# A change to a kernel

A Trainium2 kernel in raw Bass. Each change is traced through the code before it is run; then its result is given, and at the end why.

## The inputs

From the reference program:

~~~python
D_MODEL = 1024
BATCH = 1
SEQ = 512
DEPTH = 2
N_MEM = 256
EPS = 1e-6
HEAD_DIM = 128
RET_HEADS = D_MODEL // (2 * HEAD_DIM)
RET_DK = HEAD_DIM
RET_DV = HEAD_DIM
RET_CHUNK = 128
ROPE_BASE = 10000.0
HG_HEADS = D_MODEL // (2 * HEAD_DIM)
HG_DK = HEAD_DIM
HG_DV = HEAD_DIM
HG_CHUNK = 64
F_FLOOR = 1e-6
DSA_HEADS = D_MODEL // HEAD_DIM
DSA_HD = HEAD_DIM
DSA_BRANCHES = ((128, 1), (512, 4), (2048, 16))
DSA_BLOCK = 128
REL_BUCKETS = 32
REL_MAX_DIST = 2048
XA_HEADS = 4
XA_HD = D_MODEL // XA_HEADS
D_FF = ((8 * D_MODEL // 3 + 127) // 128) * 128
CONV_W = 3
N_EVEN = (DEPTH + 1) // 2
N_ODD = DEPTH // 2
EV_SIZES = (RET_HEADS * RET_DK, RET_HEADS * RET_DK, RET_HEADS * RET_DV, RET_HEADS * RET_DV,
            HG_HEADS * HG_DK, HG_HEADS * HG_DK, HG_HEADS * HG_DV, HG_HEADS * HG_DV)
EV_IN = sum(EV_SIZES)
EV_OUT = RET_HEADS * RET_DV + HG_HEADS * HG_DV
OD_IN = 3 * DSA_HEADS * DSA_HD
OD_OUT = DSA_HEADS * DSA_HD
HEAD_DIM_2 = 64
D_ATTN = D_MODEL // 2
def setup_inputs(seed=0):
    out = dict(first_inputs(seed))
    for name, value in second_inputs(seed + 1).items():
        if name != "x":
            out[name + "_2"] = value
    return out
def setup_inputs(seed=0):
    import zlib
    import numpy as np
    out = dict(_drawn_inputs(seed))
    spreads = {}
    factors = {'ev_ret_norm_g': 3.48,
     'ev_hg_norm_g': 3.3,
     'od_q_norm_g': 8.0,
     'od_k_norm_g': 8.0,
     'xa_norm_g': 8.0,
     'xa_mem_norm_g': 6.813,
     'xa_q_norm_g': 8.0,
     'xa_k_norm_g': 8.0,
     'ffn_conv_b': 4.454,
     'q_norm_g_2': 21.444,
     'k_norm_g_2': 8.0,
     'norm_ffn_g_2': 3.242,
     'pool_scale_2': 3.101}
    for name, (base, spread) in spreads.items():
        noise = np.random.default_rng([zlib.crc32(name.encode()), seed]).standard_normal(out[name].shape)
        drawn = base * np.exp(spread * noise) if base else spread * noise
        out[name] = jnp.asarray(drawn.astype(out[name].dtype))
    for name, factor in factors.items():
        out[name] = (out[name] * factor).astype(out[name].dtype)
    return out
~~~

## The kernel

This version passes the check below. Parts that the changes do not touch are left out, as marked.

~~~python
import contextlib
import math
import numpy as np
import concourse.bass as bass
from concourse import mybir
F32 = mybir.dt.float32
F32R = mybir.dt.float32r
I32 = mybir.dt.int32
ALU = mybir.AluOpType
ACT = mybir.ActivationFunctionType
AX = mybir.AxisListType
P = 128
S = 512
M = 256
D = 1024
KT = D // P
ST = S // P
# ... lines 18 to 21 left out
UNIT = 2048
# ... lines 23 to 47 left out
PV_LAG = 5
HG_BLOCK = 4
# ... lines 50 to 56 stand in the diff
    half = P // 2
    inv = (1.0 / (np.float32(10000.0) ** (np.arange(half, dtype=np.float32) / half))).astype(np.float32)
# ... lines 59 to 93 left out
        self.base, self.off = 0, 0
# ... lines 95 to 105 left out
        self.eng, self.sem = eng, chain_sem
        self.job = Pos()
        self.unit = Pos()
# ... lines 109 to 117 left out
        self.lay = Pos()
# ... lines 119 to 127 left out
    def link(self, ins):
        ins.then_inc(self.sem, 1)
        self.chain.off += 1
        self.eng.wait_ge(self.sem, self.chain.v)
    @contextlib.contextmanager
    def repeat(self, n, **per):
        before = {k: (pos.base, pos.off) for k, pos in self.all.items()}
# ... lines 135 to 139 left out
        for k, (base, off) in before.items():
# ... lines 141 to 145 left out
        before = {k: (pos.base, pos.off) for k, pos in self.all.items()}
# ... lines 147 to 153 left out
def program(nc, a, out, scratch):
    ctx = contextlib.ExitStack()
    with ctx:
        WS_T = 44
        base = (nc.sbuf_base + 31) // 32 * 32
        ws = ctx.enter_context(nc.sbuf_tensor("ws", [P, WS_T, S], F32))
        assert nc.sbuf_base - base == WS_T * S * 4
        wsr = nc.alloc_sbuf_tensor_at("wsr", [P, WS_T, S], F32R, offset=base)
        def sb(name, shape, dt=F32):
            return ctx.enter_context(nc.sbuf_tensor(name, shape, dt))
        def sem(name):
            return ctx.enter_context(nc.semaphore(name))
        x = sb("x", [P, KT, S])
        hH = sb("hH", [P, KT, S], F32R)
        hL = sb("hL", [P, KT, S], F32R)
# ... lines 169 to 178 left out
        hmask_at = nc.sbuf_base - 6 * P * 4
        rbt = hmask[:, 0:4, :].rearrange("p a b -> p (a b)")
# ... lines 181 to 192 left out
        rsb = sb("rsb", [P, 32])
        gqk = sb("gqk", [P, 6])
        lbt = sb("lbt", [P, 24])
        mxt = sb("mxt", [P, 4])
        den = sb("den", [P, 4])
# ... lines 198 to 205 stand in the diff
        st = psS[:, 0, 0:64]
        QR, KR, V0, RG, SD, GQ, KEY, CUM, GI, GG, DEC, RST = 0, 4, 8, 12, 16, 19, 23, 27, 31, 35, 39, 43
# ... lines 208 to 214 left out
        FQ, FK, FV, FP, CDEC, FNC, FPT, CX, CB, CC, PX_, PINV, PL = 0, 4, 8, 12, 42, 16, 24, 32, 34, 36, 38, 40, 42
# ... lines 216 to 225 left out
        for half in (8, 16, 32, 64, 128):
# ... lines 227 to 247 left out
        job_done, job_free, piece_done = sem("job_done"), sem("job_free"), sem("piece_done")
# ... lines 249 to 267 left out
        b_done, b_read = sem("b_done"), sem("b_read")
        rv_done, os_ready = sem("rv_done"), sem("os_ready")
# ... lines 270 to 275 stand in the diff
        ln_in, ln_ready, scan_ready = sem("ln_in"), sem("ln_ready"), sem("scan_ready")
        he_exp, hz_ready, hs_done, hm_ready, hc_ready = (sem("he_exp"), sem("hz_ready"), sem("hs_done"),
# ... lines 278 to 285 left out
        pooled_done = sem("pooled_done")
# ... lines 287 to 296 left out
        def col2(name, i, n=1):
            o = P2[name][0] + i
            return pc[:, o:o + n]
        LAYER = dict(job=JOBS_2, unit=UNITS_2, sq=12, stat=6, bc=6, row=32, rw=16, sm=2, hd=FT // 2, piece=8,
                     lay=1, ar=14, mg=8, mh=4, pv=4)
        block = ctx.enter_context(nc.Block())
        @block.sync
        def _(sp):
            half = UNIT // 2
# ... lines 306 to 309 left out
            sp.dma_start(raw[:, 0, 0:half], a["units"][0][:, 0:half]).then_inc(half_in, 16)
            load_x(1)
            sp.dma_start(raw[:, 0, half:UNIT], a["units"][0][:, half:UNIT]).then_inc(raw_in[0], 16)
# ... lines 313 to 347 left out
        def _(pe):
# ... lines 349 to 351 left out
            def take_job():
                pe.wait_ge(job_free, c.job.v + 1)
            def end_job(mm):
                mm.then_inc(job_done, 1)
                c.job.off += 1
# ... lines 357 to 389 left out
            def stats(kind, m, ntt=ST, npairs=4, st=st, added=None):
                if m == 0:
                    wait(pe, ms_ready, c.stat.v)
                if added is None:
                    pe.wait_ge(sq_ready, c.sq.v + 1)
                else:
                    pe.wait_ge(pair_ready, added)
                for tt in range(ntt):
                    for t in range(2 if added is None else 1):
                        lhs = sq[:, c.sq.p, t, tt * P:tt * P + P]
                        if kind == "all":
                            mm = pe.matmul(st[:, tt:tt + 1], lhs, ones[:, 0:1],
                                           start=(m == 0 and t == 0 and tt == 0),
                                           stop=(m == npairs - 1 and t == 1), skip_group_check=True)
                        elif kind == "pair":
                            col = m * ntt + tt
                            mm = pe.matmul(st[:, col:col + 1], lhs, ones[:, 0:1], start=(t == 0),
                                           stop=(t == 1 or added is not None))
                        elif kind == "tile":
                            col = (2 * m + t) * ntt + tt
                            mm = pe.matmul(st[:, col:col + 1], lhs, ones[:, 0:1], start=True, stop=True)
                        else:
                            col = ((2 * m + t) * ntt + tt) * 2
                            mm = pe.matmul(st[:, col:col + 2], lhs, halves[:, 0:2], start=True, stop=True)
                mm.then_inc(sq_used, 1)
                c.sq.off += 1
                if m == npairs - 1:
                    c.stat.off += 1
# ... lines 418 to 427 left out
            def spread(w=S, o=None, pair=False):
                pe.wait_ge(cols_ready, c.bc.v + 1)
                if o is None:
                    o = psT[:, c.bc.p, :]
                for tt in range(w // P):
                    if pair:
                        col = wide[:, c.bc.p, tt * P:tt * P + P]
                    else:
                        col = wide[:, c.bc.p, tt:tt + 1].to_broadcast([P, P])
                    mm = pe.transpose(o[:, tt * P:tt * P + P], col, ident[:])
                mm.then_inc(rb_ready, 1)
                c.bc.off += 1
# ... lines 440 to 452 left out
            def residual(op, pieces=None, mem=False, operand=None, begun=None, final=False):
                for jj in range(4):
# ... lines 455 to 473 left out
                    if mem and jj == 0:
                        for m in range(4):
# ... lines 476 to 482 stand in the diff
                    pe.wait_ge(rl_ready, c.rw.v + k + 1)
                    if k == KT - 1:
                        total()
# ... lines 486 to 491 stand in the diff
                    end_job(two_tiles(h_op, range(KT), operand=first))
                    c.unit.off += 1
# ... lines 494 to 499 stand in the diff
                pe.wait_ge(ms_ready, keys_read + 2)
# ... lines 501 to 570 left out
            for l in range(2):
                if l == 0:
# ... lines 573 to 636 left out
                    for lev in range(8):
                        for h in range(4):
# ... lines 639 to 646 left out
                            k_, q_ = ws[:, (ZB if lev == 0 else KEY) + h, :], ws[:, ZA + h, :]
# ... lines 648 to 715 left out
                else:
# ... lines 717 to 770 left out
                    def score(r):
                        h, qt = r // ST, r % ST
                        return pe.matmul(psS[:, r % 2, 0:(qt + 1) * P], ws[:, OQ + h, qt * P:qt * P + P],
                                         ws[:, OK + h, 0:(qt + 1) * P], start=True, stop=True)
                    pe.wait_ge(kv_ready, c.lay.v + 1)
                    pe.wait_ge(ms_ready, c.stat.v)
                    for s_ in range(32 + PV_LAG):
# ... lines 778 to 790 left out
                        if r >= 0:
                            h, qt = r // ST, r % ST
# ... lines 793 to 828 left out
                def score(r):
                    h, qt = r // ST, r % ST
# ... lines 831 to 841 left out
                def last_values(s_):
# ... lines 843 to 846 left out
                    if 2 <= s_ <= 5:
# ... lines 848 to 851 left out
                        if s_ == 5:
                            end_job(mm)
                            c.unit.off += 1
                attention(16, lambda r: 2, lambda r: ws[:, XP + r % 4, 0:M], score, pv, 1, p_exp, l, keys_read,
                          last_values)
# ... lines 857 to 872 stand in the diff
                                    k == 0, k == KT - 1, swap=True)
                    return mm
                take_unit()
# ... lines 876 to 882 stand in the diff
                spread(o=psT[:, 1, :], pair=True)
# ... lines 884 to 896 left out
                def value_quarter(tt):
# ... lines 898 to 901 left out
                    mm = token(tt, G[:, c.job.p * 2, (tt % 2) * 256:(tt % 2) * 256 + 256])
                    if tt % 2 == 1:
                        end_job(mm)
                    if tt == 3:
                        c.unit.off += 1
                def key_norm():
                    pe.wait_ge(ms_ready, c.stat.v)
                    spread(o=G[:, 3, :], pair=True)
                def fill(s_):
                    if 12 <= s_ < 16:
                        value_quarter(s_ % 4)
                    elif s_ < 36:
                        quarter(s_ % 4)
                    if s_ == 5:
                        pe.wait_ge(job_free, before + 2)
                        stats("half", 0, npairs=1, st=G[:, 3, :])
                    elif s_ == 9:
                        key_norm()
                    elif s_ == 11:
                        pe.wait_ge(kn_read, (c.lay.v - 2) * 2 - 1)
                        key_norm()
                    elif s_ == 13:
                        pe.wait_ge(pv_free, c.pv.v + 1)
                        stats("half", 0, npairs=1, st=G[:, 1, :])
                def score(r):
                    h, qt = fox_row(r)
                    lo = 64 * (h % 2)
                    return pe.matmul(psS[:, r % 2, 0:(qt + 1) * P],
                                     ws[lo:lo + 64, FQ + h // 2, qt * P:qt * P + P],
                                     ws[lo:lo + 64, FK + h // 2, 0:(qt + 1) * P], start=True, stop=True)
                def pv_pair(r):
                    qt = fox_row(r)[1]
                    for kt in range(qt + 1):
                        for h in (fox_row(r)[0], fox_row(r + 1)[0]):
                            lo = 64 * (h % 2)
                            mm = pe.matmul(G[lo:lo + 64, (h // 2) % 2 * 2 + 1, qt * P:qt * P + P],
                                           ws[:, FV + kt, h * 64:h * 64 + 64], fpt[:, h % 2, kt, qt * P:qt * P + P],
                                           start=(kt == 0), stop=(kt == qt))
# ... lines 940 to 945 stand in the diff
                        if d == 4:
                            pe.wait_ge(kv_ready, c.lay.v + 1)
                        elif d == 8:
                            pe.wait_ge(kn_read, (c.lay.v - 2) * 2)
# ... lines 950 to 966 left out
                    if r >= 0:
                        pe.wait_ge(pt_ready, c.row.v + (r + 2))
                        if r == 8:
                            pe.wait_ge(kn_read, (c.lay.v - 2) * 2)
# ... lines 971 to 980 left out
                c.lay.off += 1
                for n in range(2):
                    pe.wait_ge(pv_free, c.pv.v - 1 + n)
# ... lines 984 to 990 stand in the diff
                        o = 2 * jj + t
                        dst = G[:, c.job.p * 2 + t, :] if bank is None else bank[:, t, :]
                        mm = passes(dst, (KT + o) * P, (KT + o + 1) * P, pd_op, o // 4, slice(0, S), True, True)
                    if bank is None:
                        end_job(mm)
                    else:
                        mm.then_inc(pooled_done, 1)
# ... lines 998 to 1000 left out
                pe.wait_ge(cvl_ready, c.lay.v - 3)
# ... lines 1002 to 1023 left out
        def _(act):
            c = Counts(act, act_chain)
            activation = nc.scalar.activation
            def split(done=job_done, count=None):
                g = c.unit
                act.wait_ge(raw_in[g.p], (g.base + (g.off - g.p)) * 8 + 16)
                if count is not None:
                    act.wait_ge(done, count)
                activation(wH[:, g.p, :], raw[:, g.p, :], ACT.Copy).then_inc(wh_ready, 1)
                g.off += 1
            def step(read=None, unit=True):
                act.wait_ge(job_done, c.job.v + 1)
                g = G[:, c.job.p * 2:c.job.p * 2 + 2, :]
                if read:
                    read(g)
                c.job.off += 1
                if unit:
                    split(job_done, c.job.v)
            def square(src, w=S):
# ... lines 1043 to 1045 left out
            def store(dst, func):
                def read(g):
                    activation(dst, g, func).then_inc(act_read, 1)
                    c.ar.off += 1
                return read
            def heads(oH, w=S, src=None):
                for k in range(len(oH)):
                    act.wait_ge(tn_ready, c.nrm.v + 1)
                    activation(oH[k], src(k) if src else tn[:, k % 2, 0:w], ACT.Copy).then_inc(nh_ready, 1)
                    c.nrm.off += 1
            h_tiles = [hH[:, k, :] for k in range(KT)]
            def residual(pieces=False, mem=None, gain=None, begun=False, final=False):
# ... lines 1058 to 1061 left out
                for jj in range(4):
# ... lines 1063 to 1075 left out
                    if gain:
                        for k in (2 * jj, 2 * jj + 1):
                            activation(hH[:, k, :], x[:, k, :], ACT.Identity, scale=gain(k)).then_inc(rh_ready, 1)
# ... lines 1079 to 1107 left out
            def copy_rows(pt, at=lambda r: (r // ST, r % ST), n=None):
                def copy(r):
                    h, qt = at(r)
# ... lines 1111 to 1114 left out
            def ffn(l, gain, final=False):
                def pair_step(i):
# ... lines 1117 to 1131 left out
                    activation(aH[:, bass.ds(i * 2, 2), :], sq[:, 1], ACT.Copy).then_inc(ffn_h, 1)
# ... lines 1133 to 1139 left out
            half = UNIT // 2
            def chunk(m):
                act.wait_ge(x_in[m], 16)
                for k in (2 * m, 2 * m + 1):
                    activation(hH[:, k, :], x[:, k, :], ACT.Identity, scale=col1(0, "mix", k)).then_inc(rh_ready, 1)
# ... lines 1145 to 1150 left out
            activation(wH[:, 0, 0:half], raw[:, 0, 0:half], ACT.Copy).then_inc(w0_round, 1)
# ... lines 1152 to 1155 left out
            activation(wH[:, 0, half:UNIT], raw[:, 0, half:UNIT], ACT.Copy).then_inc(wh_ready, 1)
# ... lines 1157 to 1165 left out
            def bias_exps():
# ... lines 1167 to 1173 left out
                act.dma_start(scratch.rearrange("h (p w) -> h p w", w=E_W + 1)[:, :, 0:E_W],
                              bs.unsqueeze(1).to_broadcast([8, P, E_W])).then_inc(bias_out, 16)
# ... lines 1176 to 1178 left out
            for l in range(2):
# ... lines 1180 to 1227 left out
                else:
# ... lines 1229 to 1240 left out
                    def head_out(h):
                        act.wait_ge(pv_done, c.pv.v + h + 1)
                        activation(wsr[:, OQ + h, :], G[:, 1 + 2 * (h % 2), :], ACT.Copy).then_inc(pvh_ready, 1)
# ... lines 1244 to 1280 left out
                def between(s_):
                    if s_ == 7:
                        c.job.off += 1
                    split(job_done, c.job.v)
# ... lines 1285 to 1287 left out
                ffn(l, (lambda k: col1(1, "mix", k)) if l == 0 else (lambda k: col2("mix", k)))
            for l in c.layers(2, chain=2, **LAYER):
                act.dma_start(ws[:, PINV:PINV + 2, :], a["pool_inv"].rearrange("p (a b) -> p a b", b=S))\
                    .then_inc(pinv_in, 16)
# ... lines 1292 to 1304 stand in the diff
                    if t == 0:
                        wait(act, sq_used, c.sq.v - 1)
                        activation(sq[:, c.sq.p, 0, :], G[:, c.job.p * 2, :], ACT.Square).then_inc(act_read, 1)
                        c.ar.off += 1
                    else:
                        activation(sq[:, c.sq.p, 1, :], G[:, c.job.p * 2, :], ACT.Square).then_inc(sq_ready, 1)
# ... lines 1311 to 1331 left out
                def pool_heads():
                    act.wait_ge(pd_ready, (c.lay.v - 2) * 2)
                    activation(wsr[0:64, PX_:PX_ + 2, :], sq[0:64, 0], ACT.Copy)
                    activation(wsr[64:P, PX_:PX_ + 2, :], sq[64:P, 1], ACT.Copy).then_inc(pdh_ready, 1)
                copy = copy_rows(fpt, fox_row)
                def heads_out(m):
                    act.wait_ge(pv_done, c.pv.v + 1)
                    activation(wsr[:, FQ + m, :], G[:, 1 + 2 * (m % 2), :], ACT.Copy).then_inc(pvh_ready, 1)
                    c.pv.off += 1
                for d in range(16 + 3):
                    if d < 16:
                        for r in (2 * d, 2 * d + 1):
                            act.wait_ge(mx_ready, c.row.v + (r + 1))
# ... lines 1345 to 1359 left out
                def gates(first=0):
                    for jj in range(first, 4):
                        step()
                        act.wait_ge(job_free, c.job.v + 2)
# ... lines 1364 to 1370 stand in the diff
                gates()
                for jj in range(4):
# ... lines 1373 to 1384 left out
        def _(dve):
            c = Counts(dve, dve_chain)
            V = nc.vector
            def split():
                g = c.unit
                dve.wait_ge(wh_ready, g.v + 1)
                V.tensor_tensor(wL[:, g.p, :], raw[:, g.p, :], wH[:, g.p, :].bitcast(F32), ALU.subtract)\
                    .then_inc(wl_ready, 1)
                g.off += 1
# ... lines 1394 to 1402 left out
            def step(read=None, unit=True, act_too=False):
                dve.wait_ge(job_done, c.job.v + 1)
                if act_too:
                    dve.wait_ge(act_read, c.ar.v + 1)
                    c.ar.off += 1
                g = G[:, c.job.p * 2:c.job.p * 2 + 2, :]
                if read:
                    read(g)
                else:
                    dve.wait_ge(job_free, c.job.v + 2)
                    V.memset(tick[:, 0:1], 0.0).then_inc(job_free, 1)
                c.job.off += 1
                if unit:
                    split()
            def store(dst, form=lambda g: g, mul=None):
                def read(g):
                    if mul is None:
                        V.tensor_copy(dst, form(g)).then_inc(job_free, 1)
                    else:
                        V.tensor_scalar(dst, form(g), mul, None, ALU.mult).then_inc(job_free, 1)
                return read
            quarters = lambda g: g.rearrange("p a (b c) -> p (a b) c", c=256)
            def squared(m, read):
                def both(g):
                    dve.wait_ge(sq_ready, c.sq.v + (m + 1))
                    read(g)
                return both
            def rstd(pairs, cols, count):
                c.sq.off += pairs
                dve.wait_ge(sq_used, c.sq.v)
                V.tensor_scalar(ms[:, 0:cols], st[:, 0:cols], 1.0 / count, EPS, ALU.mult, ALU.add).then_inc(ms_ready, 1)
                c.stat.off += 1
                dve.wait_ge(rs_ready, c.stat.v)
            def fold(m):
                a_, b_ = (c.sq.off + m) % 2, (c.sq.off + m + 1) % 2
                if m:
# ... lines 1439 to 1441 left out
                    V.tensor_tensor(sq[:, a_], sq[:, a_], sq[:, b_], ALU.add).then_inc(sq_used, 1)
                if m == 3:
                    dve.wait_ge(sq_used, c.sq.v + 3)
                    V.tensor_tensor(sq[:, a_, 0, :], sq[:, a_, 0, :], sq[:, a_, 1, :], ALU.add).then_inc(sum_ready, 1)
# ... lines 1446 to 1450 left out
            def rstd_raw(pairs, dst, dup, count):
# ... lines 1452 to 1457 left out
                V.tensor_scalar(ms[:, 0:32], ms[:, 0:32], 1.0 / count, EPS, ALU.mult, ALU.add).then_inc(ms_ready, 1)
# ... lines 1459 to 1461 left out
            def rstd_part(at):
                c.sq.off += 1
                dve.wait_ge(sq_used, c.sq.v)
                over = rb2[:, 0:8].unsqueeze(1).to_broadcast([P, 2, 8])
                c.link(V.tensor_tensor(ms[:, 0:16].rearrange("p (n c) -> p n c", n=2),
                                       at[:, 0:16].rearrange("p (n c) -> p n c", n=2), over, ALU.mult))
                V.tensor_scalar(ms[:, 0:16], ms[:, 0:16], 1.0 / 64, EPS, ALU.mult, ALU.add).then_inc(ms_ready, 1)
                c.stat.off += 1
            def rstd_part_scaled(dst):
                dve.wait_ge(rs_ready, c.stat.v)
                d = dst.rearrange("p (n c) -> p n c", n=2)
                c.link(V.tensor_tensor(d, d, rbc[:, 0:8].unsqueeze(1).to_broadcast([P, 2, 8]), ALU.mult))
# ... lines 1474 to 1487 left out
            def columns(first, n=ST):
                wait(dve, rb_ready, c.bc.v - 1)
                V.tensor_copy(wide[:, c.bc.p, 0:n], rsb[:, first:first + n]).then_inc(cols_ready, 1)
                c.bc.off += 1
            def column_pairs(first):
                wait(dve, rb_ready, c.bc.v - 1)
                V.tensor_copy(wide[:, c.bc.p, :].rearrange("p (n c) -> p n c", c=64),
                              rsb[:, first:first + 8].unsqueeze(2).to_broadcast([P, 8, 64])).then_inc(cols_ready, 1)
                c.bc.off += 1
            def norm(src, gain, w=S, tiles=range(KT)):
                dve.wait_ge(rb_ready, c.bc.v)
                bank = (c.bc.off - 1) % 2
# ... lines 1500 to 1504 left out
            def half_step(read, unit=False):
                dve.wait_ge(job_done, c.job.v + 1)
                read(G[:, c.job.p * 2, :]).then_inc(job_free, 1)
# ... lines 1508 to 1510 left out
            def last_tiles():
                split()
                for t in range(2):
                    dve.wait_ge(tile_done, t + 1)
                    V.tensor_tensor(x[:, 6 + t, :], x[:, 6 + t, :], G[:, c.job.p * 2 + t, :], ALU.add).then_inc(tile_out, 1)
            def residual(pieces=False, mem=None, gain=None, begun=False, final=False):
                for jj in range(4):
# ... lines 1518 to 1523 left out
                    def add(g):
# ... lines 1525 to 1653 left out
            half = UNIT // 2
# ... lines 1655 to 1658 left out
                    V.scalar_tensor_tensor(hL[:, k, :], x[:, k, :], col1(0, "mix", k), hH[:, k, :].bitcast(F32),
                                           ALU.mult, ALU.subtract).then_inc(rl_ready, 1)
# ... lines 1661 to 1686 left out
            for l in range(2):
                if l == 0:
# ... lines 1689 to 1704 left out
                    def forget(jj):
                        dve.wait_ge(act_read, c.ar.v + 1)
                        c.ar.off += 1
                        f2, k2 = ws[:, CUM + 2 * jj:CUM + 2 * jj + 2, :], ws[:, KEY + 2 * jj:KEY + 2 * jj + 2, :]
                        for t in range(2):
                            h = 2 * jj + t
                            ins = V.tensor_scalar(f2[:, t, :], f2[:, t, :], oml[:, h:h + 1], lb[:, h:h + 1],
                                                  ALU.mult, ALU.add)
                        c.link(ins)
                        c.link(V.tensor_scalar(k2, f2, -1.0, 1.0, ALU.mult, ALU.add))
                        c.link(V.tensor_scalar(f2, f2, F_FLOOR, None, ALU.max))
# ... lines 1716 to 1825 left out
                    def grow(h, half):
                        k0, q1 = blocks(ws[:, KEY + h, :], half)[0], blocks(ws[:, ZA + h, :], half)[1]
                        pair = sums[half][:, h, :].rearrange("p (n two) -> p n two", two=2)
# ... lines 1829 to 1868 left out
                else:
# ... lines 1870 to 1898 left out
                    def row(r):
                        h, qt = r // ST, r % ST
# ... lines 1901 to 1911 left out
                    def head_out(h):
                        dve.wait_ge(pvh_ready, c.pv.v + h + 1)
                        V.tensor_tensor(wsr[:, OK + h, :], G[:, 1 + 2 * (h % 2), :], wsr[:, OQ + h, :].bitcast(F32),
                                        ALU.subtract).then_inc(pv_free, 1)
# ... lines 1916 to 1948 left out
                def add_pair(j, w):
                    dve.wait_ge(sq_ready, c.sq.v + j + 1)
                    s2 = sq[:, (c.sq.off + j) % 2]
                    V.tensor_tensor(s2[:, 0, 0:w], s2[:, 0, 0:w], s2[:, 1, 0:w], ALU.add).then_inc(pair_ready, 1)
# ... lines 1953 to 1998 left out
                def between(s_):
                    if s_ == 0:
                        dve.wait_ge(rb_ready, c.bc.v)
                        key_scale(3).then_inc(last_ready, 1)
                    elif s_ == 1:
                        query_norm(2)
                    elif s_ == 2:
                        step(queries(3), unit=False)
                    elif s_ == 3:
                        query_norm(3)
                    elif s_ == 4:
                        split()
                        c.sq.off += 4
                    elif s_ == 7:
                        step(values(3), unit=False)
                    elif 8 <= s_ < 12:
                        split_part(s_ - 8)
                attention(16, xprobs, row, lambda m: wsr[:, XOH + 2 * m:XOH + 2 * m + 2, :],
                          lambda m: wsr[:, XOL + 2 * m:XOL + 2 * m + 2, :], 1, between)
                residual(gain=lambda k: col1(l, "ffn", k))
                if l == 0:
                    ffn(0, lambda k: col1(1, "mix", k))
# ... lines 2021 to 2051 stand in the diff
                column_pairs(8)
                step(tokens(ws[:, FV:FV + 4, 0:256], 2))
                dve.wait_ge(rb_ready, c.bc.v)
                V.tensor_tensor(ws[:, FK + 1, :], ws[:, FK + 1, :], psT[:, 1, :], ALU.mult).then_inc(keys_ready, 1)
                dve.wait_ge(job_free, c.job.v + 2)
                dve.wait_ge(keys_ready, c.lay.v - 1)
                V.memset(tick[:, 0:1], 0.0).then_inc(kv_ready, 1)
                probs = lambda r: ws[:, FP + r % 4, 0:(fox_row(r)[1] + 1) * P]
                def row(r):
                    h, qt = fox_row(r)
                    n = (qt + 1) * P
                    col = ((h // 2) * 4 + qt) * 2 + h % 2
                    if r in (0, 8):
                        dve.wait_ge(c_in[r // 8], (c.lay.v - 2) * 16)
# ... lines 2066 to 2070 left out
                def half(read, unit=False):
                    dve.wait_ge(job_done, c.job.v + 1)
                    read(G[:, c.job.p * 2, :]).then_inc(job_free, 1)
# ... lines 2074 to 2086 left out
                def half_values(t):
# ... lines 2088 to 2093 left out
                    half(read, unit=(t == 1))
                def half_scaled(t, dst):
                    half(lambda g: V.tensor_tensor(ws[:, dst + t, :], g, rbt, ALU.mult), unit=(t == 1))
                def half_keys(t):
                    k_ = ws[:, FK + 2 + t, :]
                    dve.wait_ge(rb_ready, c.bc.v)
                    V.tensor_tensor(k_, k_, G[:, 3, :], ALU.mult).then_inc(kn_read, 1)
                def fill(s_):
                    if s_ == 2:
                        half_raw(0, ws[:, FK + 2, :])
                    elif s_ == 4:
                        half_raw(1, ws[:, FK + 3, :])
                    elif s_ == 6:
                        rstd_part(G[:, 3, :])
                        half_raw(0, ws[:, FQ + 2, :], gqk[:, 5:6])
                    elif s_ == 8:
                        rstd_part_scaled(rsb[:, 0:16])
                        column_pairs(0)
                        half_raw(1, ws[:, FQ + 3, :], gqk[:, 5:6])
# ... lines 2113 to 2132 left out
                        n = (s_ - 30) // 2
                        half_scaled(n % 2, GATE + n // 2 * 2)
                def heads_out(m):
                    dve.wait_ge(pv_done, c.pv.v + 1)
                    dve.wait_ge(pvh_ready, c.pv.v + 1)
                    V.tensor_tensor(wsr[:, FK + m, :], G[:, 1 + 2 * (m % 2), :], wsr[:, FQ + m, :].bitcast(F32),
                                    ALU.subtract).then_inc(pv_free, 1)
                    c.pv.off += 1
                u, pa, pb = ws[:, PX_:PX_ + 2, :], sq[:, 0], sq[:, 1]
                lo, hi = slice(0, 64), slice(64, P)
                def window(dst, src, lag):
                    c.link(V.tensor_tensor(dst[:, :, lag:S], src[:, :, lag:S], src[:, :, 0:S - lag], ALU.add))
                    c.link(V.tensor_copy(dst[:, :, 0:lag], src[:, :, 0:lag]))
                def pooled(n):
                    if n == 0:
                        dve.wait_ge(pinv_in, (c.lay.v - 2) * 16)
# ... lines 2149 to 2164 left out
                def pooled_low():
                    dve.wait_ge(pdh_ready, c.lay.v - 3)
                    for t, rows in ((pa, lo), (pb, hi)):
                        ins = V.tensor_tensor(wsr[rows, PL:PL + 2, :], t[rows], wsr[rows, PX_:PX_ + 2, :].bitcast(F32),
                                              ALU.subtract)
                    ins.then_inc(pdl_ready, 1)
                for d in range(16 + 3):
                    if d == 7:
                        rstd_part(G[:, 1, :])
                    if d < 16:
                        for r in (2 * d, 2 * d + 1):
                            dve.wait_ge(s_done, c.row.v + (r + 1))
                            row(r)
                    if d < 16:
# ... lines 2179 to 2196 left out
                def pools(jj):
                    def read(g):
                        dve.wait_ge(act_read, c.ar.v + 1)
                        c.ar.off += 1
                        for t in range(2):
                            ins = V.scalar_tensor_tensor(ws[:, MG + 2 * jj + t, :], g[:, t, :], col2("ps", 2 * jj + t),
                                                         ws[:, GATE + 2 * jj + t, :], ALU.mult, ALU.mult)
# ... lines 2204 to 2212 stand in the diff
                for tap, lag in ((2, 0), (1, 1), (0, 2)):
                    for t in range(2):
                        w = col2("cw", tap * 2 + t)
# ... lines 2216 to 2222 left out
                dve.wait_ge(cvh_ready, c.lay.v - 3)
# ... lines 2224 to 2247 left out
        def _(pool):
# ... lines 2249 to 2263 left out
            def tails(oH, oL, w=S, src=None):
                for k in range(len(oH)):
                    pool.wait_ge(nh_ready, c.nrm.v + 1)
                    W.tensor_tensor(oL[k], src(k) if src else tn[:, k % 2, 0:w], oH[k].bitcast(F32), ALU.subtract).then_inc(nl_ready, 1)
# ... lines 2268 to 2274 left out
            def ffn():
                with c.repeat(FT // 2, hd=1) as i:
                    pool.wait_ge(ffn_h, c.hd.v + 1)
                    W.tensor_tensor(aL[:, bass.ds(i * 2, 2), :], sq[:, 1], aH[:, bass.ds(i * 2, 2), :].bitcast(F32),
                                    ALU.subtract).then_inc(ffn_ready, 1)
                    c.hd.off += 1
            def level_sums():
                pool.wait_ge(tn_ready, c.nrm.v + 4)
                pool.wait_ge(t4_ready, 1)
                for i, half in enumerate((8, 16, 32, 64, 128)):
                    if i:
                        pool.wait_ge(tb_ready, i)
                    pair = sums[half // 2].rearrange("p h (n two) -> p h n two", two=2)
                    W.tensor_tensor(sums[half], pair[:, :, :, 0], pair[:, :, :, 1], ALU.mult).then_inc(tb_ready, 1)
# ... lines 2289 to 2313 left out
            for l in c.layers(2, chain=CHAIN_P, job=JOBS_2, stat=6, hd=FT // 2, lay=1, mg=8, mh=4):
# ... lines 2315 to 2322 left out
                for jj in range(4):
                    pool.wait_ge(mgh_ready, c.mh.v + 1)
                    W.tensor_tensor(wsr[:, MGL + 2 * jj:MGL + 2 * jj + 2, :], ws[:, MG + 2 * jj:MG + 2 * jj + 2, :],
                                    wsr[:, MGH + 2 * jj:MGH + 2 * jj + 2, :].bitcast(F32), ALU.subtract).then_inc(mgl_ready, 1)
# ... lines 2327 to 2342 left out
def _in_units(w):
    half = w.shape[1] // 2
# ... lines 2345 to 2359 left out
        both = np.zeros((P, UNIT), np.float32)
# ... lines 2361 to 2395 left out
~~~

## The check

Each version is built for the chip and then run in the instruction-level simulator with its race detector on. The run must end, and the outputs must be finite and agree with the reference within bounds. A version can fail by a data race, a semaphore race, a deadlock, NaN or inf, wrong values, a read of memory that it has not written, or a refusal by the build. The simulator fills memory that was never written with NaN and refuses most reads of bytes that still belong to an earlier tile.

## Change 1, to the kernel above

~~~diff
--- before.py
+++ after.py
@@ -50,7 +50,7 @@
 def fox_row(r):
     return 2 * (r // 8) + r % 2, r % 8 // 2
 E_W = 640
-FW = 7 * 8 + P
+FW = 7 * 8 + 32
 CHAIN_2, CHAIN_P = 128, 0
 def tables():
     t = np.arange(S, dtype=np.float32)
@@ -198,8 +198,7 @@
         rden = sb("rden", [P, 4])
         tick = sb("tick", [P, 4])
         fwr = sb("fwr", [P, KT, 8])
-        fH = sb("fH", [P, FW], F32R)
-        fL = nc.alloc_sbuf_tensor_at("fL", [P, FW], F32R, offset=hmask_at + 4 * P * 4)
+        fG = sb("fG", [P, FW])
         G = ctx.enter_context(nc.psum_tensor("G", [P, 4, S], F32))
         psS = ctx.enter_context(nc.psum_tensor("psS", [P, 2, S], F32))
         psT = ctx.enter_context(nc.psum_tensor("psT", [P, 2, S], F32))
@@ -270,6 +269,7 @@
         rs_done, rp_ready = sem("rs_done"), sem("rp_ready")
         mean_done, xc_ready = sem("mean_done"), sem("xc_ready")
         fw_in, fw_ready, f_act, c_ready = sem("fw_in"), sem("fw_ready"), sem("f_act"), sem("c_ready")
+        f_done, f_read, f_sum = sem("f_done"), sem("f_read"), sem("f_sum")
         pv_done, pvh_ready, pv_free = sem("pv_done"), sem("pvh_ready"), sem("pv_free")
         c_out, c_in = sem("c_out"), [sem("c_in0"), sem("c_in1")]
         kn_read, k0_ready = sem("kn_read"), sem("k0_ready")
@@ -476,7 +476,7 @@
                             stats("all", m, ntt=2)
                     if mem and jj == 1:
                         spread(w=M)
-            def first_jobs(spread_out=True, halves_in=False):
+            def first_jobs(spread_out=True, halves_in=False, between=None, keys=None):
                 def first(k):
                     if halves_in and k == 4:
                         take_unit()
@@ -486,6 +486,8 @@
                 def second(k):
                     if k == 2 and spread_out:
                         spread()
+                    elif k == 4 and keys:
+                        keys()
                 if halves_in:
                     pe.wait_ge(w0_ready, 1)
                     take_job()
@@ -494,6 +496,8 @@
                 else:
                     plain(h_op, operand=first)
                 c.rw.off += 8
+                if between:
+                    between()
                 plain(h_op, operand=second)
             def attention(rows, nk, probs, score, pv, per_job, scores_read, l, keys_read, fill):
                 pe.wait_ge(kv_ready, c.lay.v + 1)
@@ -857,16 +861,14 @@
                 residual(xo_op, operand=stored(c.job.off))
                 ffn()
             for l in c.layers(2, **LAYER):
-                first_jobs()
-                stats("half", 0, npairs=1)
-                pe.wait_ge(fw_ready, c.lay.v - 2)
-                take_job()
-                for k in range(KT):
-                    for n, (w, h) in enumerate(((fH, hH), (fH, hL), (fL, hH))):
-                        mm = pe.matmul(G[:, c.job.p * 2, :], w[:, k * 8:k * 8 + P], h[:, k, :],
-                                       start=(k == 0 and n == 0), stop=(k == KT - 1 and n == 2))
-                end_job(mm)
-                stats("half", 0, npairs=1)
+                def forget_gates():
+                    pe.wait_ge(fw_ready, c.lay.v - 2)
+                    for k in range(KT):
+                        g = 32 * (k % 4)
+                        mm = pe.matmul(psS[g:g + 32, 1, :], fG[:, k * 8:k * 8 + 32], x[:, k, :],
+                                       start=k < 4, stop=k >= 4)
+                    mm.then_inc(f_done, 1)
+                first_jobs(between=forget_gates, keys=lambda: stats("half", 0, npairs=1))
                 def token(tt, o):
                     for k in range(KT):
                         mm = passes(o, k * 256, k * 256 + 256, h_op, k, slice(tt * P, tt * P + P),
@@ -876,7 +878,9 @@
                 take_job()
                 for tt in range(ST):
                     mm = token(tt, G[:, c.job.p * 2 + tt // 2, (tt % 2) * 256:(tt % 2) * 256 + 256])
-                    if tt == 1:
+                    if tt == 0:
+                        stats("half", 0, npairs=1)
+                    elif tt == 1:
                         spread(o=psT[:, 0, :], pair=True)
                 end_job(mm)
                 c.unit.off += 1
@@ -940,6 +944,7 @@
                     return mm
                 pe.wait_ge(k0_ready, c.lay.v - 2)
                 pe.wait_ge(ms_ready, c.stat.v)
+                pe.wait_ge(f_read, c.lay.v - 2)
                 before = c.job.v
                 for d in range(16 + 2):
                     if d < 16:
@@ -984,7 +989,7 @@
                     plain(h_op)
                 take_unit()
                 pe.wait_ge(pdl_ready, c.lay.v - 3)
-                for jj, bank in enumerate((None, psS, psT, None)):
+                for jj, bank in enumerate((None, None, psT, None)):
                     if bank is None:
                         take_job()
                     for t in range(2):
@@ -1292,13 +1297,12 @@
                 act.dma_start(fwr[:], a["units"][bass.ds(l * UNITS_2 + (sum(UNITS_1) + 10), 1)]
                               .rearrange("u p (k c) -> p (u k) c", c=P)[:, 0:KT, 0:8]).then_inc(fw_in, 16)
                 step(square)
-                step(square)
-                act.wait_ge(job_free, c.job.v + 3)
-                c.job.off += 1
+                act.wait_ge(f_sum, c.lay.v - 2)
                 ft = lambda n: ws[0:8, FNC + n, :]
                 c.link(activation(ft(0), ft(3), ACT.Abs, bias=fbc[:, 0:1]))
                 c.link(activation(ft(1), ft(0), ACT.Exp, scale=-1.0))
                 activation(ft(2), ft(1), ACT.Ln, bias=1.0).then_inc(f_act, 1)
+                step(square)
                 step()
                 def half_square(t):
                     act.wait_ge(job_done, c.job.v + 1)
@@ -1364,7 +1368,7 @@
                         store(ws[:, GATE + 2 * jj:GATE + 2 * jj + 2, :], ACT.Sigmoid)(
                             ws[:, GATE + 2 * jj:GATE + 2 * jj + 2, :])
                 gates(2)
-                c.job.off += 1
+                c.job.off += 2
                 step()
                 act.wait_ge(cv_ready, c.lay.v - 3)
                 activation(wsr[:, CC:CC + 2, :], ws[:, CX:CX + 2, :], ACT.Copy).then_inc(cvh_ready, 1)
@@ -2021,31 +2025,35 @@
                 else:
                     ffn(1, lambda k: col2("mix", k), lambda: second_gains(par2[:, 0:1, :], fb[:, 0:1]))
             for l in c.layers(2, chain=CHAIN_2, **LAYER):
+                dve.wait_ge(fw_in, (c.lay.v - 2) * 16)
+                V.memset(fG[:, 64:FW], 0.0)
+                V.tensor_tensor(fG[:, 0:64].rearrange("p (k c) -> p k c", c=8), fwr[:],
+                                col2("mix", 0, KT).unsqueeze(2).to_broadcast([P, KT, 8]), ALU.mult).then_inc(fw_ready, 1)
                 rstd(4, ST, D)
                 by_token(2)
                 columns(0)
-                step(squared(0, store(ws[:, FK:FK + 2, :])))
-                dve.wait_ge(fw_in, (c.lay.v - 2) * 16)
-                c.link(V.memset(fH[:, 64:FW].bitcast(F32), 0.0))
-                c.link(V.memset(fL[:, 64:FW].bitcast(F32), 0.0))
-                fw = fwr[:].rearrange("p k c -> p (k c)")
-                c.link(V.tensor_copy(fH[:, 0:64], fw))
-                V.tensor_tensor(fL[:, 0:64], fw, fH[:, 0:64].bitcast(F32), ALU.subtract).then_inc(fw_ready, 1)
-                step(squared(1, store(ws[:, FQ:FQ + 2, :], mul=gqk[:, 5:6])))
+                step(squared(0, store(ws[:, FK:FK + 2, :])), unit=False)
+                ft = lambda n: ws[0:8, FNC + n, :]
+                four = ws[0:40, FNC + 4, :]
+                dve.wait_ge(f_done, c.lay.v - 2)
+                c.link(V.tensor_copy(four, psS[64:104, 1, :]))
+                V.tensor_tensor(four, four, psS[0:40, 1, :], ALU.add).then_inc(f_read, 1)
+                dve.wait_ge(f_read, c.lay.v - 2)
+                c.link(V.tensor_copy(ft(5), ws[32:40, FNC + 4, :]))
+                c.link(V.tensor_tensor(ft(5), ft(5), ft(4), ALU.add))
+                split()
                 spread_rms()
-                rstd_part(st)
-                rstd_part_scaled(rsb[:, 0:16])
-                column_pairs(0)
-                ft = lambda n: ws[0:8, FNC + n, :]
-                def forget(g):
-                    V.tensor_tensor(ft(3), g[0:8, 0, :], rbt[0:8, :], ALU.mult).then_inc(job_free, 1)
-                step(forget, unit=False)
+                V.tensor_tensor(ft(3), ft(5), rbt[0:8, :], ALU.mult).then_inc(f_sum, 1)
                 rstd_part(st)
                 dve.wait_ge(f_act, c.lay.v - 2)
                 c.link(V.tensor_scalar(ft(3), ft(3), fbc[:, 0:1], 0.0, ALU.add, ALU.min))
                 c.link(V.tensor_tensor(ft(3), ft(2), ft(3), ALU.subtract))
                 V.tensor_tensor_scan(ws[0:8, CDEC, :], ones[0:8, 0:1].to_broadcast([8, S]), ft(3), 0.0,
                                      ALU.mult, ALU.add).then_inc(c_ready, 1)
+                rstd_part_scaled(rsb[:, 0:16])
+                column_pairs(0)
+                step(squared(0, store(ws[:, FQ:FQ + 2, :], mul=gqk[:, 5:6])))
+                rstd_part(st)
                 rstd_part_scaled(rsq[:, 0:16])
                 dve.wait_ge(rb_ready, c.bc.v)
                 V.tensor_tensor(ws[:, FK, :], ws[:, FK, :], psT[:, 0, :], ALU.mult).then_inc(k0_ready, 1)
@@ -2204,9 +2212,9 @@
                         return ins
                     return read
                 step(lambda g: pools(0)(g).then_inc(job_free, 1))
-                for jj, bank in ((1, psS), (2, psT)):
-                    dve.wait_ge(pooled_done, (c.lay.v - 4) * 2 + jj)
-                    pools(jj)(bank)
+                step(lambda g: pools(1)(g).then_inc(job_free, 1), unit=False)
+                dve.wait_ge(pooled_done, c.lay.v - 3)
+                pools(2)(psT)
                 step(lambda g: pools(3)(g).then_inc(job_free, 1))
                 z, y = ws[:, CC:CC + 2, :], ws[:, CX:CX + 2, :]
                 c.link(V.tensor_tensor(z, z, y, ALU.mult))
~~~

### Trace

1. Diff, in order.
 - `FW` goes from 184 to 88 columns.
 - `fH`/`fL` (F32R) become one F32 buffer `fG`.
 - New semaphores `f_done`, `f_read`, `f_sum`.
 - PE `first_jobs` gains `between` and `keys` callbacks.
 - PE loop: the forget job in `G` becomes `forget_gates`, writing four quadrants of `psS` bank 1. Key stats move into the second job, query stats to `tt == 0` of the token job.
 - PE waits `f_read` before the fox scores.
 - Pools: jj=1 becomes a normal `G` job instead of `psS`.
 - ACT: one skipped job goes, a wait on `f_sum` arrives, and the later skip becomes 2.
 - DVE: `fG` is built at the layer start; gate sums go through `ws` tiles 20 and 21; steps are reordered; `pools(1)` takes a job; `pooled_done` counts once per layer.

2. Shapes of `forget_gates`. For k=0, lhsT is `fG[:, 0:32]`; for k=7 it is `fG[:, 56:88]`, which ends at FW=88. The output goes to partitions g=0,32,64,96 for k=0..3 with `start`, and the same four for k=4..7 with `stop`. Do four open groups in one bank clear each other? The Trainium skill's PSUM page gives the zero region as bank × written quadrants, so groups in different quadrants are independent. Rows g..g+7 hold the wanted columns of k; rows g+8..g+31 hold finite neighbours.

3. The sum. `four` = psS[64:104], then += psS[0:40]. Rows 0..7 hold quadrants 0+2, rows 32..39 quadrants 1+3. `ft(5)` copies `ws[32:40]`, then adds `ft(4)`. All eight k terms are present. Each DVE instruction has at most one PSUM input, and the two-SBUF add has both inputs at partition 0. The copy is linked; the add is followed by the wait on `f_read`; the last two are linked. The scale matches too: formerly h = x·mix, now the mix gain sits in `fG` and x is raw.

4. Ordering of `fG` and x. The first layer waits `fw_in` at 16 and `fw_ready` at 1, both from `c.lay.v - 2`, the same expression as before. The memset of columns 64..87 precedes the signalling multiply on DVE. Is x final when PE reads it? The first job waits `rl_ready` up to k=7, and hL is formed from x, so all eight tiles are done. PE's `f_read` wait stands before the first fox score, which covers bank 1.

5. Deadlock question: ACT now waits `f_sum` before squaring job 2. `f_sum` needs `f_done` (PE, after job 1) and `spread_rms` (PE spread at k=2 of job 2). The k=4 stats need job 1's square, which ACT issues before that wait. DVE `rstd_part` then gets `sq_used`, and `f_act` follows `f_sum`. `squared(0)` after one `rstd_part` equals the old `squared(1)`. No cycle appears. The body of `spread_rms` is left out, so whether it links its write of `rbt` before the immediate read in `ft(3)` cannot be seen.

6. Job totals per layer: one removed (forget), one added (jj=1), so JOBS_2 still fits. `pooled_done`: the old wait `(c.lay.v - 4) * 2 + 1` implies lay.v=4 in the first layer, so the new `c.lay.v - 3` is 1, matching one increment. The ACT skip of 2 matches pools jobs 0 and 1.

7. Between those two points every job number is one lower, so `c.job.p` is flipped. Which accesses name fixed `G` banks in that stretch? `pv_pair` writes `G[lo:lo + 64, (h // 2) % 2 * 2 + 1, ...]`: heads 0,1 in bank 1; 2,3 in bank 3; 4,5 in bank 1; 6,7 in bank 3. Half jobs use `G[:, c.job.p * 2, :]`, bank 0 or 2, so a flip there meets no PV bank.

8. The token job is a full job on two banks and now sits in the other pair. Can PV for heads 0,1 hit its bank 1? PV reads FV, which DVE makes by emptying that token job, so any order protecting FV also frees the bank. The bank 3 stats at s_=5 wait `job_free, before + 2`, by which the earlier full jobs are freed.

9. After attention come `for n in range(2): pe.wait_ge(pv_free, c.pv.v - 1 + n)` and, on the next line, `plain(h_op)`: two full jobs into both banks of slot `c.job.p`. `pv_free` rises once per `heads_out(m)`, m=0..3, with `pv=4` per layer. The n=1 wait can ask for at most base+4, so n=0 asks for at most base+3: m=2 (bank 1) emptied, m=3 (bank 3) not. This is safe only if the n=0 job uses banks 0,1.

10. Parity by count. Old: 2 first jobs, forget, token, then half jobs at two fill steps each: s_ 0..11 gives 6, 12..15 gives 2, 16..35 gives 10. That is 4+18=22, even, so the n=0 job has the parity of the layer's first job. The staggered wait protects it only for slot 0, banks 0 and 1; with slot 1 the old code would already overwrite bank 3 unprotected. New: 3+18=21, so the n=0 job lands in slot 1, banks 2 and 3. The conclusion rests on one fewer job, not on the exact half-job count.

11. Could another wait cover bank 3? `take_job` needs `job_free` of c.job.v+1, which is all jobs up to the one two before, and those are gate half jobs. `heads_out` signals `pvh_ready` and `pv_free`, not `job_free`. The unit for n=0 was split earlier, under the two-buffer scheme. PE issues the last PV and reaches n=0 with base+3 possibly already met, while ACT `activation(wsr[:, FQ + m, :], G[:, 1 + 2 * (m % 2), :], ...)` and DVE's subtract for m=3 read bank 3. No printed line orders PE's write after them. The PSUM page says PE writing a bank × quadrant while another engine reads it is a collision.

12. Remaining: pools jj=2 in psT follows as before, and from the added job on parity is restored. SBUF use shrinks.

13. Ranking: the gate arithmetic, its semaphores and counts hold. The flipped slot makes the first gate job after the fox attention overwrite `G` bank 3 while heads 6,7 are still read there, on ordinary schedules. The unseen link in `spread_rms` is a lesser doubt, also of the race kind. The forecast is a data race on PSUM.

Verdict before the run: it fails with a data race (chance of passing: 14 in 100).

### Result

The version failed with a data race.

~~~text
PsumBankConflict: PSUM bank conflict (core 0): Activation READ(G) and the earlier PE WRITE(G) both use PSUM bank 3, partitions 0-31, and nothing orders them: the earlier instruction is PE instruction #8708 and engine Activation is only synchronized with PE instructions through #8702.
Prior Instruction I-8440 :  PE Matmult out=[dt.float32@G_set+1536:[[2048, 128], [1, 512]]] in=[dt.float32r@hH_set:[[4096, 128], [1, 512]], dt.float32r@wL_set+128:[[4096, 128], [1, 128]]] start_tensor_calc=False stop_tensor_calc=False tile_size=(128, 128) tile_position=(0, 0) 
Current Instruction I-14205 : ACT Activation wait:S[pv_done]>=12 out=[dt.float32r@wsr_49_set+1536:[[22528, 128], [1, 512]]] in=[dt.float32@G_set+1536:[[2048, 128], [1, 512]], 0, 1, 0] func=ActivationFunctionType.Copy  update:S[pvh_ready]++1
~~~

## Trying a fix

Steps 9 to 11 found this: PE #8708 is the first gate job writing `G` bank 3, while Activation, behind `pv_done` >= 12, still reads it for `m=3`. The `n=0` wait stops at 11. With the slots flipped it must ask for all four `pv_free` counts.

~~~diff
--- before.py
+++ after.py
@@ -986,5 +986,5 @@
                 c.lay.off += 1
                 for n in range(2):
-                    pe.wait_ge(pv_free, c.pv.v - 1 + n)
+                    pe.wait_ge(pv_free, c.pv.v)
                     plain(h_op)
                 take_unit()
~~~

DVE raises the fourth `pv_free` only after `pvh_ready`, so both bank 3 reads finish before PE writes slot 1. The `n=1` job already asked for this count, so it is reachable unless DVE or ACT consumes the `n=0` job before emptying `m=3`; that order lies partly in left-out lines and would deadlock. The removed job's parity may also hide a later clash, but the printed fixed banks look guarded. A pass is likely. Chance of passing: 83 in 100.

The patched version passed the check.

The run confirms that waiting for all four `pv_free` counts removes the bank 3 conflict and does not deadlock; the patched version was not run on a chip. It cures the fault. It gives up the overlap of the `n=0` job with the emptying of `m=3`, and the `n=1` wait now repeats a count already met. The order of `heads_out(3)` and the gate steps, partly in left-out lines, was a guess that the pass bears out.

## Why change 1 failed

A wait that leaves one head pair unemptied fits only a job whose banks that pair does not use. Before the change the n=0 job took banks 0 and 1, and m=2 had already left bank 1. A chip could be harmed: the Trainium skill's PSUM page says a TensorE write during a ScalarE read of one bank and quadrant raises `PSUM_COLLISION` and returns wrong data. Head values overwritten before ACT reads them are lost.

The trace in hindsight. Steps 9 to 11 decided it and hold. The half-job count 6 + 2 + 10 = 18 rests partly on the unprinted body of `quarter`, but the message confirms slot 1. Step 11's remark that the unit "was split earlier" also rests on left-out lines. The lesser doubt about the unseen link in `spread_rms` (steps 5 and 13) was not what failed: the patched version leaves that code alone and passes. It also leaves alone the gate arithmetic, the `f_sum` chain and the job counts of steps 2 to 6.

To carry over. When a change removes or adds a job in a scheme that alternates PSUM slots, recount the slot of every later job up to where parity is restored, and check each staggered wait that lets a job start while particular fixed banks are still being read.
